# Split-precision matmul order on the tensor engine: first gate projection of the merge phase and first query projection

A Trainium2 kernel in raw Bass, reviewed for correctness before it was run.

## The reference

~~~python
import jax, jax.numpy as jnp
from jax import lax
import numpy as np
D_MODEL = 1024
BATCH = 1
SEQ = 512
DEPTH = 1
RMS_EPS = 1e-6
N_MOD = 6
POOL_WINDOWS = (2, 4, 8, 16)
POOL_WIDTH = D_MODEL // 2
POOL_GROUP = POOL_WIDTH // len(POOL_WINDOWS)
MLA_HEADS = 8
QK_NOPE = D_MODEL // 16
QK_ROPE = D_MODEL // 32
V_HEAD = D_MODEL // 16
Q_LORA = D_MODEL // 4
KV_LORA = D_MODEL // 8
ROPE_THETA = 10000.0
Q_BLOCK = 128
MLA_WIDTH = MLA_HEADS * V_HEAD
IN_WIDTH = POOL_WIDTH + Q_LORA + KV_LORA + QK_ROPE + 2 * D_MODEL
PEER_HEADS = 8
PEER_KEYS = 128
PEER_EXPERTS = PEER_KEYS * PEER_KEYS
PEER_QUERY = 256
PEER_TOPK = 16
PEER_CHUNK = 128
kernel_name = "hybrid_pool_mla_peer_block"
def rmsnorm(x, gain):
    xf = x.astype(jnp.float32)
    y = xf * lax.rsqrt(jnp.mean(xf * xf, axis=-1, keepdims=True) + RMS_EPS)
    return (y * gain.astype(jnp.float32)).astype(x.dtype)
def rope_tables(seq, dtype):
    pos = jnp.arange(seq, dtype=jnp.float32)
    inv = 1.0 / (ROPE_THETA ** (jnp.arange(0, QK_ROPE, 2, dtype=jnp.float32) / QK_ROPE))
    ang = pos[:, None] * inv[None, :]
    ang = jnp.concatenate([ang, ang], axis=-1)
    return jnp.cos(ang).astype(dtype), jnp.sin(ang).astype(dtype)
def apply_rope(x, cos, sin):
    half = x.shape[-1] // 2
    rot = jnp.concatenate([-x[..., half:], x[..., :half]], axis=-1)
    return x * cos + rot * sin
def multiscale_pool(xp, w_group, scale):
    b, s, _ = xp.shape
    ng = len(POOL_WINDOWS)
    xg = xp.reshape(b, s, ng, POOL_GROUP).astype(jnp.float32)
    csp = jnp.concatenate([jnp.zeros((b, 1, ng, POOL_GROUP), jnp.float32),
                           jnp.cumsum(xg, axis=1)], axis=1)
    t = jnp.arange(s)
    pooled = []
    for g, w in enumerate(POOL_WINDOWS):
        upper = csp[:, 1:, g]
        lower = jnp.concatenate([jnp.zeros((b, w - 1, POOL_GROUP), jnp.float32),
                                 csp[:, :s - w + 1, g]], axis=1)
        count = jnp.minimum(t + 1, w).astype(jnp.float32)[None, :, None]
        pooled.append((upper - lower) / count)
    mixed = (jnp.stack(pooled, axis=2) - xg).astype(xp.dtype)
    mixed = jnp.einsum('bsgc,gcd->bsgd', mixed, w_group)
    return mixed.reshape(b, s, POOL_WIDTH) * scale
def causal_block_attention(q_nope, q_rope, k_nope, k_rope, v):
    s = q_nope.shape[1]
    sm_scale = (QK_NOPE + QK_ROPE) ** -0.5
    outs = []
    for i in range(s // Q_BLOCK):
        q0, q1 = i * Q_BLOCK, (i + 1) * Q_BLOCK
        sc = (jnp.einsum('bqhd,bkhd->bhqk', q_nope[:, q0:q1], k_nope[:, :q1])
              + jnp.einsum('bqhd,bkd->bhqk', q_rope[:, q0:q1], k_rope[:, :q1]))
        sc = sc.astype(jnp.float32) * sm_scale
        qpos = q0 + jnp.arange(Q_BLOCK)[:, None]
        kpos = jnp.arange(q1)[None, :]
        sc = jnp.where(kpos <= qpos, sc, -jnp.inf)
        p = jax.nn.softmax(sc, axis=-1).astype(v.dtype)
        outs.append(jnp.einsum('bhqk,bkhd->bqhd', p, v[:, :q1]))
    return jnp.concatenate(outs, axis=1)
def latent_attention(q_lat, kv_lat, k_rope, g_q_lat, w_q_up, g_kv_lat, w_kv_up):
    b, s, _ = q_lat.shape
    cos, sin = rope_tables(s, q_lat.dtype)
    q = (rmsnorm(q_lat, g_q_lat) @ w_q_up).reshape(b, s, MLA_HEADS, QK_NOPE + QK_ROPE)
    kv = (rmsnorm(kv_lat, g_kv_lat) @ w_kv_up).reshape(b, s, MLA_HEADS, QK_NOPE + V_HEAD)
    q_nope = q[..., :QK_NOPE]
    q_rope = apply_rope(q[..., QK_NOPE:], cos[:, None, :], sin[:, None, :])
    k_nope, v = kv[..., :QK_NOPE], kv[..., QK_NOPE:]
    k_rope = apply_rope(k_rope, cos, sin)
    o = causal_block_attention(q_nope, q_rope, k_nope, k_rope, v)
    return o.reshape(b, s, MLA_WIDTH)
def peer(xn, w_query, sub_keys1, sub_keys2, expert_u, expert_v):
    b, s, d = xn.shape
    half = PEER_QUERY // 2
    q = (xn @ w_query).reshape(b, s, PEER_HEADS, PEER_QUERY)
    s1 = jnp.einsum('bshd,hkd->bshk', q[..., :half], sub_keys1)
    s2 = jnp.einsum('bshd,hkd->bshk', q[..., half:], sub_keys2)
    v1, i1 = lax.top_k(s1, PEER_TOPK)
    v2, i2 = lax.top_k(s2, PEER_TOPK)
    cand = (v1[..., :, None] + v2[..., None, :]).reshape(b, s, PEER_HEADS, PEER_TOPK * PEER_TOPK)
    sc, ci = lax.top_k(cand, PEER_TOPK)
    eidx = (jnp.take_along_axis(i1, ci // PEER_TOPK, axis=-1) * PEER_KEYS
            + jnp.take_along_axis(i2, ci % PEER_TOPK, axis=-1))
    gate = jax.nn.softmax(sc.astype(jnp.float32), axis=-1).astype(xn.dtype)
    n_chunks = (b * s) // PEER_CHUNK
    xs = xn.reshape(n_chunks, PEER_CHUNK, d)
    es = eidx.reshape(n_chunks, PEER_CHUNK, PEER_HEADS, PEER_TOPK)
    gs = gate.reshape(n_chunks, PEER_CHUNK, PEER_HEADS, PEER_TOPK)
    def chunk(args):
        xc, ec, gc = args
        act = jnp.einsum('cd,chkd->chk', xc, expert_u[ec])
        w = gc * jax.nn.gelu(act)
        return jnp.einsum('chk,chkd->cd', w, expert_v[ec])
    y = lax.map(chunk, (xs, es, gs))
    return y.reshape(b, s, d)
def setup_inputs(seed: int = 0) -> dict:
    key = jax.random.key(seed)
    ks = jax.random.split(key, 24)
    L, D = DEPTH, D_MODEL
    def nrm(k, shape, scale):
        return jax.random.normal(k, shape, jnp.float32) * scale
    def gain(k, shape):
        return 1.0 + nrm(k, shape, 0.01)
    return {
        "x": nrm(ks[0], (BATCH, SEQ, D), 1.0),
        "c": nrm(ks[1], (BATCH, D), 1.0),
        "w_ada": nrm(ks[2], (L, D, N_MOD * D), 0.5 * D ** -0.5),
        "b_ada": nrm(ks[3], (L, N_MOD * D), 0.01),
        "g_pre1": gain(ks[4], (L, D)),
        "g_post1": gain(ks[5], (L, D)),
        "w_in": nrm(ks[6], (L, D, IN_WIDTH), D ** -0.5),
        "w_pool_group": nrm(ks[7], (L, len(POOL_WINDOWS), POOL_GROUP, POOL_GROUP), POOL_GROUP ** -0.5),
        "pool_scale": 1.0 + nrm(ks[8], (L, POOL_WIDTH), 0.1),
        "w_pool_o": nrm(ks[9], (L, POOL_WIDTH, D), POOL_WIDTH ** -0.5),
        "g_q_lat": gain(ks[10], (L, Q_LORA)),
        "w_q_up": nrm(ks[11], (L, Q_LORA, MLA_HEADS * (QK_NOPE + QK_ROPE)), Q_LORA ** -0.5),
        "g_kv_lat": gain(ks[12], (L, KV_LORA)),
        "w_kv_up": nrm(ks[13], (L, KV_LORA, MLA_HEADS * (QK_NOPE + V_HEAD)), KV_LORA ** -0.5),
        "w_mla_o": nrm(ks[14], (L, MLA_WIDTH, D), MLA_WIDTH ** -0.5),
        "w_out": nrm(ks[15], (L, D, D), D ** -0.5),
        "g_pre2": gain(ks[16], (L, D)),
        "g_post2": gain(ks[17], (L, D)),
        "w_query": nrm(ks[18], (L, D, PEER_HEADS * PEER_QUERY), D ** -0.5),
        "sub_keys1": nrm(ks[19], (L, PEER_HEADS, PEER_KEYS, PEER_QUERY // 2), (PEER_QUERY // 2) ** -0.5),
        "sub_keys2": nrm(ks[20], (L, PEER_HEADS, PEER_KEYS, PEER_QUERY // 2), (PEER_QUERY // 2) ** -0.5),
        "expert_u": nrm(ks[21], (L, PEER_EXPERTS, D), D ** -0.5),
        "expert_v": nrm(ks[22], (L, PEER_EXPERTS, D), 0.1),
    }
def reference(x, c, w_ada, b_ada, g_pre1, g_post1, w_in, w_pool_group, pool_scale, w_pool_o,
              g_q_lat, w_q_up, g_kv_lat, w_kv_up, w_mla_o, w_out, g_pre2, g_post2,
              w_query, sub_keys1, sub_keys2, expert_u, expert_v):
    h = x
    split_at = np.cumsum([POOL_WIDTH, Q_LORA, KV_LORA, QK_ROPE, D_MODEL]).tolist()
    for l in range(DEPTH):
        mod = jax.nn.silu(c) @ w_ada[l] + b_ada[l]
        shift1, scale1, gate1, shift2, scale2, gate2 = jnp.split(mod[:, None, :], N_MOD, axis=-1)
        xn = rmsnorm(h, g_pre1[l]) * (1.0 + scale1) + shift1
        proj = xn @ w_in[l]
        x_pool, q_lat, kv_lat, k_rope, gate_a, gate_b = jnp.split(proj, split_at, axis=-1)
        y_pool = multiscale_pool(x_pool, w_pool_group[l], pool_scale[l]) @ w_pool_o[l]
        y_mla = latent_attention(q_lat, kv_lat, k_rope, g_q_lat[l], w_q_up[l],
                                 g_kv_lat[l], w_kv_up[l]) @ w_mla_o[l]
        merged = jax.nn.sigmoid(gate_a) * y_pool + jax.nn.sigmoid(gate_b) * y_mla
        h = h + gate1 * rmsnorm(merged @ w_out[l], g_post1[l])
        xn2 = rmsnorm(h, g_pre2[l]) * (1.0 + scale2) + shift2
        y2 = peer(xn2, w_query[l], sub_keys1[l], sub_keys2[l], expert_u[l], expert_v[l])
        h = h + gate2 * rmsnorm(y2, g_post2[l])
    return h
_drawn_inputs = setup_inputs
def setup_inputs(seed=0):
    import zlib
    import numpy as np
    out = dict(_drawn_inputs(seed))
    spreads = {}
    factors = {'g_pre1': 3.284, 'g_post1': 3.279, 'g_q_lat': 8.0, 'g_kv_lat': 6.67, 'g_post2': 8.0}
    for name, (base, spread) in spreads.items():
        noise = np.random.default_rng([zlib.crc32(name.encode()), seed]).standard_normal(out[name].shape)
        drawn = base * np.exp(spread * noise) if base else spread * noise
        out[name] = __import__('jax').numpy.asarray(drawn.astype(out[name].dtype))
    for name, factor in factors.items():
        out[name] = (out[name] * factor).astype(out[name].dtype)
    return out
~~~

## The kernel before

This version passed the check below.

Parts that the change does not touch are left out, as marked.

~~~python
from contextlib import ExitStack
import concourse.bass as bass
from concourse import mybir
F32 = mybir.dt.float32
F32R = mybir.dt.float32r
BF16 = mybir.dt.bfloat16
U32 = mybir.dt.uint32
ALU = mybir.AluOpType
ACT = mybir.ActivationFunctionType
AX_X = mybir.AxisListType.X
P = 128
SEQ, D = 512, 1024
NT, ND = SEQ // P, D // P
HALF = 512
POOL_G = 4
Q_LORA, KV_LORA, ROPE = 256, 128, 32
LAT = Q_LORA + KV_LORA + ROPE
HEADS, NOPE, VH = 8, 64, 64
QK = NOPE + ROPE
SM_SCALE = float(QK) ** -0.5
EPS = 1e-6
RH, TOPK, KEYS = 8, 16, 128
SIDES = 2 * RH
NEG = -3.0e38
KH = 2
ADA_FIRST, ADA_ATT, ADA_MERGE = 4, 4, 4
W_IN = 0
W_MERGE = W_IN + 2 * KH
W_OUT = W_MERGE + 2 * 6
W_QUERY = W_OUT + 2 * KH
N_W = W_QUERY + 4 * KH
RING = 3
STREAM = [("A", 0), ("A", 1), ("W", W_IN), ("A", 2), ("A", 3), ("A", 4), ("A", 5), ("A", 6), ("W", W_IN + 1), ("A", 7)]
# ... lines 34 to 39 left out
PLACE = {block: j for j, block in enumerate(STREAM)}
SHIFT1, SCALE1, GATE1, SHIFT2, SCALE2, GATE2 = range(6)
CHUNKS = [(SCALE1, 0), (SHIFT1, 0), (SCALE1, 1), (SHIFT1, 1)]
CHUNKS += [(vec, half) for vec in (GATE1, SHIFT2, SCALE2, GATE2) for half in range(2)]
PAIRS = KEYS // 2
QUADS = 4
TURNS = P // (4 * QUADS)
E_FIRST, E_BETWEEN, E_BESIDE, E_TAIL = 6, 4, TURNS // 2, 6
GOUT = 8
EARLY = E_FIRST + (NT - 1) * E_BETWEEN + NT * E_BESIDE + E_TAIL
FULL = PAIRS - EARLY
OUT_ORDER = [(0, 0), (1, 0), (0, 1), (2, 0), (1, 1), (3, 0), (2, 1), (3, 1)]
OUT_DONE = [max(OUT_ORDER.index((i, c)) for c in range(2)) + 1 for i in range(NT)]
UNITS = NT * HEADS
YJ = NT * 2
YB = 4
def build(nc, x, c_col, b_ada, g_pre1, g_post1, g_pre2, g_post2, g_q, g_kv, wstream, w_q_up, w_kv_up,
          w_group, pool_scale, keys, pool_band, rope_cos, rope_sin, ident_in, mask_in, iota_in,
          expert_u, expert_v, out):
    g_scratch = nc.dram_tensor("g_scratch", (KEYS, KEYS, SEQ), F32, kind="Internal").ap()
    h_scratch = nc.dram_tensor("h_scratch", (P, NT * D), F32, kind="Internal").ap()
    act_scratch = nc.dram_tensor("act_scratch", (EARLY, P, 2 * SEQ), F32, kind="Internal").ap()
    base = (nc.sbuf_base + 31) // 32 * 32
    ctx = ExitStack()
    with ctx:
        def sem(name):
            return ctx.enter_context(nc.semaphore(name))
        def at(name, kb, shape, dt=F32):
            return nc.alloc_sbuf_tensor_at(name, shape, dt, offset=base + int(kb * 1024))
        bank = [ctx.enter_context(nc.psum_tensor(f"bank{i}", [P, HALF], F32)) for i in range(8)]
# ... lines 70 to 84 left out
        QT = at("QT", 98, [QK, HEADS, SEQ])
        KT = at("KT", 114, [QK, HEADS, SEQ])
# ... lines 87 to 257 left out
        freed = []
        def two(signal, value):
            halves = sum(1 for x in freed if x[0] is s_half)
            freed.extend([(s_half, halves + 1), (signal, value)])
# ... lines 262 to 273 left out
        SCORE_BANK = (0, 1, 6)
        ADA_BANK = [4, 5, 6, 7] + [7] * ADA_ATT + [4, 5, 6, 7]
        ATT_ADA = 4 * KH + 1
        STEPS = UNITS + 6
        block = ctx.enter_context(nc.Block())
        @block.sync
        def _(sp):
# ... lines 281 to 297 left out
            for j, (kind, b) in enumerate(STREAM):
                if j >= RING:
                    k0, b0 = STREAM[j - RING]
                    sp.wait_ge(s_ada if k0 == "A" else s_wlo2, b0 + 1)
                sp.dma_start(ring[:, j % RING, :, :], wstream[j].rearrange("p (k n) -> p k n", k=4)
                             ).then_inc(s_ring[j % RING], 16)
# ... lines 304 to 397 left out
        def _(pool):
            nc.gpsimd.memset(ones[:], 1.0)
            nc.gpsimd.memset(mod[:, 0:2, :], 0.0).then_inc(s_zero, 1)
            def low_weight(b):
                pool.wait_ge(s_whi2, b + 1)
                nc.gpsimd.tensor_tensor(w2[:, b % 2, 1, :, :], ring[:, PLACE["W", b] % RING, :, :],
                                        w2[:, b % 2, 0, :, :].bitcast(F32), ALU.subtract).then_inc(s_wlo2, 1)
            for b in range(N_W):
                if b == W_MERGE:
# ... lines 407 to 452 left out
        def _(act):
# ... lines 454 to 456 left out
            def high_weight(b):
                j = PLACE["W", b]
                act.wait_ge(s_ring[j % RING], 16 * (j // RING + 1))
                if b >= 2:
                    act.wait_ge(*freed[b - 2])
                a.activation(w2[:, b % 2, 0, :, :], ring[:, j % RING, :, :], ACT.Copy).then_inc(s_whi2, 1)
            def high_x(i, n, b0):
                act.wait_ge(s_xtr, n)
                for b in range(2):
                    last = a.activation(xh[:, 4 * b:4 * b + 4, i * P:(i + 1) * P],
                                        bank[b0 + b][:].rearrange("p (k t) -> p k t", k=4), ACT.Copy)
                last.then_inc(s_xT, 1)
            act.wait_ge(s_x, 16 * (NT + 1))
            for i in range(NT):
# ... lines 471 to 485 left out
            def high_x1(d):
                act.wait_ge(s_xm, d + 1)
                a.activation(xh[:, d, :], xT[:, d, :], ACT.Copy).then_inc(s_x1h, 1)
            act.wait_ge(s_r1, 1)
            scale_x(0)
# ... lines 491 to 572 left out
            for c in range(2):
                for g in range(2):
                    high_weight(b)
                    for i in range(NT):
                        act.wait_ge(s_gp, NT * (2 * c + g) + i + 1)
                        if c and g == 0:
                            act.wait_ge(s_mg, i + 1)
# ... lines 580 to 595 left out
            def out_rows(i):
                act.wait_ge(s_z, OUT_DONE[i])
                for c in range(2):
                    last = a.activation(zz[:, i, c * HALF:(c + 1) * HALF], bank[4 * c + i][:], ACT.Copy)
                last.then_inc(s_zs, 1)
                act.wait_ge(s_zs, i + 1)
# ... lines 602 to 643 left out
            def early_tile(n, s, e, loads, stored):
                if e == 0 and stored is not None:
                    act.wait_ge(s_spill[s], stored)
                gelu(n * 2 + e, s, e)
                high_u(n * 2 + (e + 2), 1 - s, e, loads)
            def early_pair(it16, n, s, n0):
                for e in range(2):
                    early_tile(n, s, e, it16 + 8 * n0 + (16 if s == 0 else 32), it16 + 8 * n0)
            def early_pairs(n0, count):
                with act.Fori(0, count // 2) as it:
                    for s in range(2):
                        early_pair(it * 16, it * 2 + (n0 + s), s, n0)
            for n in range(2):
                for e in range(2):
                    early_tile(n, n, e, 16 if n == 0 else 32, None)
            def picks_exp(i):
                act.wait_ge(s_bv, i + 1)
# ... lines 661 to 665 left out
            for i in range(NT):
                if i == 0:
                    a.sem_inc(s_gev, QUADS)
                else:
                    act.wait_ge(s_gout, 16 * GOUT * i)
                with act.Fori(0, E_BESIDE // 2) as it:
                    for s in range(2):
                        for e in range(2):
                            early_tile(it * 2 + (n0 + s), s, e, it * 16 + (8 * n0 + (16 if s == 0 else 32)),
                                       it * 16 + 8 * n0)
                            turn = 2 * s + e
# ... lines 677 to 683 left out
                if i + 1 < NT:
# ... lines 685 to 687 left out
                    n0 += E_BETWEEN
                else:
                    early_pairs(n0, E_TAIL)
            def high_v(j, s, loads):
# ... lines 692 to 697 left out
            def full_pair(j, s, loads_u, loads_v, passed):
# ... lines 699 to 703 left out
                if passed is None:
                    high_v(0, 0, 16)
                else:
                    act.wait_ge(s_y, passed)
                high_v(j + 1, 1 - s, loads_v)
# ... lines 709 to 715 left out
            with act.Fori(0, EARLY // 2 - 1) as it:
                for s in range(2):
# ... lines 718 to 720 left out
                    act.wait_ge(s_y, j * YJ)
                    high_v(j + 1, 1 - s, it * 16 + (8 * FULL + (16 if s == 0 else 32)))
            for e in range(2):
                high_w(PAIRS - 2, 0, e)
# ... lines 725 to 734 left out
        def _(dve):
            v = nc.vector
            count = [0]
            def link(ins):
                count[0] += 1
                ins.then_inc(s_chain, 1)
                dve.wait_ge(s_chain, count[0])
            def rstd(col, n, width, stage, signal=None):
                dve.wait_ge(s_sq, stage)
                for k, w in enumerate(width):
                    last = v.tensor_scalar(stat[:, col + n * k:col + n * (k + 1)], stat[:, col + n * k:col + n * (k + 1)],
                                           1.0 / w, EPS, ALU.mult, ALU.add)
# ... lines 747 to 749 left out
                last = v.reciprocal(stat[:, col:col + m], stat[:, col:col + m])
                if signal is None:
                    link(last)
                else:
                    last.then_inc(signal, 1)
            def scaled(o, rows, r, g):
                return v.scalar_tensor_tensor(o, rows, r, g, ALU.mult, ALU.mult)
            dve.wait_ge(s_sig_c, 1)
            link(v.tensor_tensor(csm[:, 1, :], csm[:, 0, :], csm[:, 1, :], ALU.mult))
            before = []
            def ada_piece(i, k):
                q, kh = divmod(i, KH)
                vec, half = CHUNKS[q]
                j = PLACE["A", i]
                m = mod[:, vec, half * HALF:(half + 1) * HALF]
                if k == 0:
                    dve.wait_ge(s_ring[j % RING], 16 * (j // RING + 1))
                if before:
                    dve.wait_ge(*before.pop())
                last = v.scalar_tensor_tensor(m, ring[:, j % RING, k, :],
                                              csm[:, 1, 4 * kh + k:4 * kh + k + 1], m, ALU.mult, ALU.add)
                if k < 3:
                    count[0] += 1
                    last.then_inc(s_chain, 1)
                    before.append((s_chain, count[0]))
                else:
                    last.then_inc(s_ada, 1)
                    before.append((s_ada, i + 1))
# ... lines 778 to 780 left out
            def ada_column(q):
# ... lines 782 to 785 left out
                if vec == SCALE1:
                    v.scalar_tensor_tensor(mcol[:, 0, cols], p, 1.0, gcol[:, cols], ALU.add, ALU.mult
                                           ).then_inc(s_mod, 1)
                else:
                    v.tensor_copy(mcol[:, 1, cols], p).then_inc(s_mod, 1)
            def ada_back(q):
                dve.wait_ge(s_adp, q + 1)
                vec, half = CHUNKS[q]
                cols = slice(half * HALF, (half + 1) * HALF)
                m, p = mod[:, vec, cols], bank[ADA_BANK[q]][:]
                if vec == SCALE2:
                    last = v.scalar_tensor_tensor(m, p, 1.0, ga[:, 0, cols], ALU.add, ALU.mult)
                elif vec in (GATE1, GATE2):
                    last = v.tensor_tensor(m, p, ga[:, 1, cols], ALU.mult)
                else:
                    last = v.tensor_copy(m, p)
                last.then_inc(s_mod, 1)
            def low_x(i, n, b0):
                dve.wait_ge(s_xT, n)
                for b in range(2):
                    k = slice(4 * b, 4 * b + 4)
                    last = v.tensor_tensor(xl[:, k, i * P:(i + 1) * P],
                                           bank[b0 + b][:].rearrange("p (k t) -> p k t", k=4),
                                           xh[:, k, i * P:(i + 1) * P].bitcast(F32), ALU.subtract)
                last.then_inc(s_xl, 1)
            dve.wait_ge(s_bias, 16)
            def low_x1(d):
                dve.wait_ge(s_x1h, d + 1)
                v.tensor_tensor(xl[:, d, :], xT[:, d, :], xh[:, d, :].bitcast(F32), ALU.subtract).then_inc(s_x1l, 1)
            ada_block(0)
            rstd(SS1, NT, [D], 1, s_r1)
            for c in range(2):
                for i in range(1 if c == 0 else 2 * KH + 2, 2 * KH * (c + 1)):
                    ada_block(i)
                if c == 0:
# ... lines 821 to 824 left out
                if c == 0:
                    dve.wait_ge(s_xraw, NT)
                else:
                    dve.wait_ge(s_x1l, ND // 2)
                for d in range(4 * c, 4 * c + 4):
                    v.tensor_scalar(xT[:, d, :], xT[:, d, :], mcol[:, 0, d:d + 1], mcol[:, 1, d:d + 1],
                                    ALU.mult, ALU.add).then_inc(s_xm, 1)
                    if c == 0:
                        for n in range(2 * d, 2 * d + 2):
                            ada_piece(2 * KH + n // 4, n % 4)
                    elif d > 4:
                        low_x1(d - 1)
# ... lines 837 to 860 left out
            HR = ROPE // 2
            def rotate(rows, i, nh):
                def tab(t, lo, hi):
                    return t[:, i:i + 1, lo:hi].to_broadcast([P, nh, hi - lo])
                t1, t2 = rtmp[:, 0, 0:nh, :], rtmp[:, 1, 0:nh, :]
                v.tensor_tensor(t1, rows, tab(rcos, 0, ROPE), ALU.mult)
                v.tensor_tensor(t2[:, :, 0:HR], rows[:, :, HR:ROPE], tab(rsin, 0, HR), ALU.mult)
                link(v.tensor_tensor(t2[:, :, HR:ROPE], rows[:, :, 0:HR], tab(rsin, HR, ROPE), ALU.mult))
                return v.tensor_tensor(rows, t1, t2, ALU.add)
            def kv_rows(i):
                dve.wait_ge(s_kvup, i + 1)
# ... lines 872 to 898 left out
            for u in range(STEPS):
                if u < UNITS:
# ... lines 901 to 905 left out
                    v.tensor_reduce(nmax[:, u:u + 1], b[:, 0:(i + 1) * P], AX_X, ALU.max,
                                    negate=True).then_inc(s_max, 1)
                if u < 4 * KH * ADA_ATT:
                    ada_piece(KH * ADA_FIRST + u // 4, u % 4)
                if u >= ATT_ADA + 2 and (u - ATT_ADA - 2) % (4 * KH) == 0:
                    ada_back(ADA_FIRST + (u - ATT_ADA - 2) // (4 * KH))
                if u >= HEADS + 2 and (u - HEADS - 2) % HEADS == 0:
                    i = (u - HEADS - 2) // HEADS
                    dve.wait_ge(s_exp, HEADS * (i + 1))
# ... lines 915 to 918 left out
                    v.tensor_tensor(osb[:], bank[4 + i % 2][:].rearrange("p (h n) -> p h n", h=HEADS),
                                    rinv[:, 8 * i:8 * i + 8].unsqueeze(2).to_broadcast([P, HEADS, VH]),
                                    ALU.mult).then_inc(s_o, 1)
                if u >= HEADS + 4 and (u - HEADS - 4) % HEADS == 0:
                    i = (u - HEADS - 4) // HEADS
                    dve.wait_ge(s_oTh, i + 1)
                    v.tensor_tensor(oT[:, 1, :, i * P:(i + 1) * P], bank[4 + i % 2][:].rearrange("p (k t) -> p k t", k=4),
                                    oT[:, 0, :, i * P:(i + 1) * P].bitcast(F32), ALU.subtract).then_inc(s_oT, 1)
            dve.wait_ge(s_bias, 48)
            a0 = KH * (ADA_FIRST + ADA_ATT)
            for c in range(2):
                for _ in range(4 - c):
                    ada_block(a0)
                    a0 += 1
                for g, s in ((0, s_ya), (1, s_yb)):
                    for i in range(NT):
# ... lines 935 to 938 left out
                        if g == 0:
                            last.then_inc(s_yad, 1)
                        else:
                            link(last)
                            dve.wait_ge(s_yad, NT * c + i + 1)
                            v.tensor_tensor(sg[:, c, i, :], sg[:, c, i, :], r, ALU.add).then_inc(s_mg, 1)
                    if c == 0 and g == 0:
                        ada_block(a0)
                        a0 += 1
# ... lines 948 to 1003 left out
            def spread(t, dim):
                return t.unsqueeze(dim).to_broadcast([P, RH, TOPK, TOPK])
            for i in range(NT):
                if i:
# ... lines 1008 to 1031 left out
                with dve.Fori(0, E_BESIDE // 2) as it:
                    for turn in range(4):
                        for q in range(QUADS):
                            dve.wait_ge(s_gmm, it * (4 * QUADS) + ((i * TURNS + turn) * QUADS + q + 1))
                            for t in range(4):
                                def col(r):
                                    return picksT[:, r, bass.ds(it * (16 * QUADS) +
                                                                (i * P + (turn * QUADS + q) * 4 + t), 1)]
                                v.tensor_scalar(hot[:, q, t, 0, :], iota[:], col(1), None, ALU.is_equal)
# ... lines 1041 to 1061 left out
            def adder(j):
                def add(r):
                    dve.wait_ge(s_y, j * YJ + (r + 1))
                    o = yacc[:, r // 2, (r % 2) * HALF:(r % 2 + 1) * HALF]
                    v.tensor_tensor(o, bank[r % YB][:], o, ALU.add).then_inc(s_yd, 1)
                return add
            dve.wait_ge(s_gmm, QUADS * (1 + NT * TURNS))
            link(v.memset(yacc[:], 0.0))
# ... lines 1070 to 1079 left out
            def scale_y(i, cols=slice(0, D)):
                return scaled(yacc[:, i, cols], yacc[:, i, cols], stat[:, SSY + i:SSY + i + 1], mod[:, GATE2, cols])
            for i in range(NT):
                for r in range(2 * i, 2 * i + 2):
                    adder(PAIRS - 1)(r)
                if i:
                    rstd_row(SSY + i - 1)
                    scale_y(i - 1).then_inc(s_ys, 1)
            rstd_row(SSY + NT - 1)
            dve.wait_ge(s_hin, 16)
            for c in range(2):
                cols = slice(c * HALF, (c + 1) * HALF)
                link(scale_y(NT - 1, cols))
                v.tensor_tensor(h[:, NT - 1, cols], h[:, NT - 1, cols], yacc[:, NT - 1, cols], ALU.add
                                ).then_inc(s_fin3, 1)
        @block.tensor
        def _(pe):
            def matmul(o, l, r, first, last):
                return nc.tensor.matmul(o, l, r, start=bool(first), stop=bool(last))
            def split(b):
                pe.wait_ge(s_wlo2, b + 1)
            PASSES = ((0, 0), (0, 1), (1, 0))
            def ada_sum(q):
                pe.wait_ge(s_ada, KH * (q + 1))
                vec, half = CHUNKS[q]
                m = mod[:, vec, half * HALF:(half + 1) * HALF]
                matmul(bank[ADA_BANK[q]][:], ones[:], m, True, True).then_inc(s_adp, 1)
            def ada_sum_columns(q):
                pe.wait_ge(s_ada, KH * (q + 1))
                vec, half = CHUNKS[q]
                for k in range(4):
                    col = half * HALF + k * P
                    last = matmul(bank[ADA_BANK[q]][:, 4 * q + k:4 * q + k + 1], mod[:, vec, col:col + P],
                                  ones[:, 0:1], True, True)
                last.then_inc(s_adp, 1)
            def transpose_rows(rows, banks):
                for k in range(ND):
                    last = nc.tensor.transpose(bank[banks + k // 4][:, (k % 4) * P:(k % 4 + 1) * P], rows(k), ident[:])
                return last
            def row_blocks(rows):
                return lambda k: rows[:, k * P:(k + 1) * P]
            pe.wait_ge(s_x, 16 * (NT + 1))
            for i in range(NT):
                pe.wait_ge(s_xs, i + 1)
                transpose_rows(row_blocks(xrow[:, i % 2, :]), 2 * i).then_inc(s_x1tr, 1)
            def project(b0, banks, signal, n=HALF):
                for kh in range(KH):
                    split(b0 + kh)
                    for i in range(NT):
                        for k in range(4):
                            for r, (xp, wp) in enumerate(PASSES):
                                last = matmul(bank[banks + i][:, 0:n],
                                              (xl if xp else xh)[:, 4 * kh + k, i * P:(i + 1) * P],
                                              w2[:, (b0 + kh) % 2, wp, k, 0:n], kh + k + r == 0,
                                              kh and k == 3 and r == 2)
                        if kh:
                            last.then_inc(signal, 1)
                    if not kh:
                        last.then_inc(s_half, 1)
            pe.wait_ge(s_zero, 1)
            pe.wait_ge(s_xraw, NT)
            for kh in range(KH):
                for q in range(2 * kh, 2 * kh + 2):
                    ada_sum_columns(q)
                split(W_IN + kh)
                for k in range(4):
                    pe.wait_ge(s_x1l, 4 * kh + k + 1)
                    for i in range(NT):
                        for r, (xp, wp) in enumerate(PASSES):
                            last = matmul(bank[i][:], (xl if xp else xh)[:, 4 * kh + k, i * P:(i + 1) * P],
                                          w2[:, kh, wp, k, :], kh + k + r == 0, kh and k == 3 and r == 2)
                        if kh and k == 3:
                            last.then_inc(s_xp, 1)
                if not kh:
                    last.then_inc(s_half, 1)
            project(W_IN + KH, 4, s_lp, LAT)
            pe.wait_ge(s_xps, NT)
            pe.wait_ge(s_pool_in, 48)
            def pool(g):
                if g >= 2:
                    pe.wait_ge(s_mx, g - 1)
                for i in range(NT):
                    o = bank[g % 2][:, i * P:(i + 1) * P]
                    last = matmul(o, xpool[:, i, g * P:(g + 1) * P], band[:, 0 if i == 0 else 1, g, :], True, i == 0)
                    if i:
                        last = matmul(o, xpool[:, i - 1, g * P:(g + 1) * P], band[:, 2, g, :], False, True)
                last.then_inc(s_mxp, 1)
            def group_map(g):
                pe.wait_ge(s_mx, g + 1)
                if g >= 2:
                    pe.wait_ge(s_ypT, g - 1)
                matmul(bank[2 + g % 2][:], wgr[:, g, :], mx[:, g % 2, :], True, True).then_inc(s_yp, 1)
            pool(0)
            for g in range(POOL_G):
                if g + 1 < POOL_G:
                    pool(g + 1)
                group_map(g)
            for i in range(NT):
                pe.wait_ge(s_ln, i + 1)
                for k in range(3):
# ... lines 1180 to 1183 left out
            def lift(i):
# ... lines 1185 to 1195 left out
                for b in range(2):
                    last = matmul(bank[2 + b][:], latT[:, 2, tok], wkvu[:, b * HALF:(b + 1) * HALF], True, True)
                last.then_inc(s_kvup, 1)
            def turn(i):
                pe.wait_ge(s_rot, i + 1)
                if i:
                    pe.wait_ge(s_QT, i)
                else:
                    pe.wait_ge(s_latT, NT)
                for hd in range(HEADS):
# ... lines 1206 to 1217 left out
                    lift(i + 1)
                turn(i)
            pe.wait_ge(s_QT, NT)
            pe.wait_ge(s_KT, NT)
            for u in range(STEPS):
                if u >= ATT_ADA and (u - ATT_ADA) % (4 * KH) == 0:
                    q = ADA_FIRST + (u - ATT_ADA) // (4 * KH)
                    if q > ADA_FIRST:
                        pe.wait_ge(s_mod, q)
                    ada_sum(q)
                if u < UNITS:
                    i, hd = divmod(u, HEADS)
                    if u >= 3:
                        pe.wait_ge(s_exp, u - 2)
                    matmul(bank[SCORE_BANK[u % 3]][:, 0:(i + 1) * P], QT[:, hd, i * P:(i + 1) * P],
                           KT[:, hd, 0:(i + 1) * P], True, True).then_inc(s_sc, 1)
                w = u - 2
                if 0 <= w < UNITS:
                    pe.wait_ge(s_exp, w + 1)
                    if w >= 2:
                        pe.wait_ge(s_prT, w - 1)
                    for k in range(w // HEADS + 1):
                        last = nc.tensor.transpose(bank[2 + w % 2][:, k * P:(k + 1) * P],
                                                   pr[:, w % 2, k * P:(k + 1) * P], ident[:])
                    last.then_inc(s_ptr, 1)
                w = u - 3
                if 0 <= w < UNITS:
                    i, hd = divmod(w, HEADS)
                    pe.wait_ge(s_prT, w + 1)
                    if hd == 0 and i >= 2:
                        pe.wait_ge(s_oT, i - 1)
                    for k in range(i + 1):
                        last = matmul(bank[4 + i % 2][:, hd * VH:(hd + 1) * VH], prT[:, w % 2, k, :], vv[:, k, hd, :],
                                      k == 0, k == i)
                    last.then_inc(s_pv, 1)
                if u >= HEADS + 3 and (u - HEADS - 3) % HEADS == 0:
                    i = (u - HEADS - 3) // HEADS
                    pe.wait_ge(s_o, i + 1)
                    for k in range(4):
                        last = nc.tensor.transpose(bank[4 + i % 2][:, k * P:(k + 1) * P],
                                                   osb[:, 2 * k:2 * k + 2, :].rearrange("p h n -> p (h n)"), ident[:])
                    last.then_inc(s_otr, 1)
            for c in range(2):
                if c:
                    pe.wait_ge(s_yad, NT)
                project(W_MERGE + 6 * c, 0, s_gp)
                if c:
                    pe.wait_ge(s_mg, NT)
                else:
                    pe.wait_ge(s_oT, NT)
                    pe.wait_ge(s_mod, ADA_FIRST + ADA_ATT)
                project(W_MERGE + 6 * c + 2, 4, s_gp)
                for g, (src, signal) in enumerate(((ypT, s_ya), (oT, s_yb))):
                    b = W_MERGE + 6 * c + 4 + g
                    split(b)
                    for i in range(NT):
                        pe.wait_ge(s_sg, 2 * NT * c + NT * g + i + 1)
                        for k in range(4):
                            for r, (xp, wp) in enumerate(PASSES):
                                last = matmul(bank[4 * g + i][:], src[:, xp, k, i * P:(i + 1) * P],
                                              w2[:, b % 2, wp, k, :], k + r == 0, k == 3 and r == 2)
                        last.then_inc(signal, 1)
            for i in range(NT):
                pe.wait_ge(s_mg, NT + i + 1)
                if i >= 2:
                    pe.wait_ge(s_xl, i - 1)
                if i == 0:
                    pe.wait_ge(s_yad, 2 * NT)
                transpose_rows(lambda k: sg[:, k // 4, i, (k % 4) * P:(k % 4 + 1) * P], 2 * (i % 2)).then_inc(s_xtr, 1)
            for q in range(ADA_FIRST + ADA_ATT, len(CHUNKS)):
                ada_sum(q)
            pe.wait_ge(s_xl, NT)
            def out_piece(i, c, kh):
                for k in range(4):
                    for r, (xp, wp) in enumerate(PASSES):
                        last = matmul(bank[4 * c + i][:], (xl if xp else xh)[:, 4 * kh + k, i * P:(i + 1) * P],
                                      w2[:, c, wp, k, :], kh + k + r == 0, kh and k == 3 and r == 2)
                return last
            for c in range(2):
                split(W_OUT + c)
                if c:
                    pe.wait_ge(s_mod, len(CHUNKS))
                for i in range(NT):
                    last = out_piece(i, c, 0)
                last.then_inc(s_half, 1)
            for i, c in OUT_ORDER:
                if i == 0:
                    split(W_OUT + 2 + c)
                out_piece(i, c, 1).then_inc(s_z, 1)
            pe.wait_ge(s_zs, NT)
            for i in range(NT):
                pe.wait_ge(s_xn[i // 2], i % 2 + 1)
                transpose_rows(row_blocks(zz[:, i, :]), 2 * i).then_inc(s_xtr, 1)
            pe.wait_ge(s_xl, 2 * NT)
            def score(n):
                for m in range(4):
                    side = (m % 2) * RH + 2 * n + m // 2
                    pe.wait_ge(s_qT, 4 * n + m + 1)
                    if n:
                        pe.wait_ge(s_scs, 4 * (n - 1) + m + 1)
                    for i in range(NT):
                        last = matmul(bank[4 + m][:, i * P:(i + 1) * P], qT[:, m, i * P:(i + 1) * P],
                                      key_sb[:, side, :], True, True)
                    last.then_inc(s_scr, 1)
            for n in range(4):
                for kh in range(KH):
                    b = W_QUERY + KH * n + kh
                    split(b)
                    for m in range(4):
                        if n and not kh:
                            pe.wait_ge(s_qT, 4 * (n - 1) + m + 1)
                        for k in range(4):
                            for r, (xp, wp) in enumerate(PASSES):
                                last = matmul(bank[m][:], w2[:, b % 2, wp, k, m * P:(m + 1) * P],
                                              (xl if xp else xh)[:, 4 * kh + k, :], kh + k + r == 0,
                                              kh and k == 3 and r == 2)
                        if kh:
                            last.then_inc(s_q, 1)
                    if not kh:
                        last.then_inc(s_half, 1)
                if n == 0:
                    pe.wait_ge(s_key, 16)
                score(n)
            def activate(k, e):
                pe.wait_ge(s_ulo, k + 1)
                b = bank[4 + e]
                for d in range(ND):
                    matmul(b[:], u_part[:, e, 0, d, :], xh[:, d, :], d == 0, False)
                    matmul(b[:], u_part[:, e, 0, d, :], xl[:, d, :], False, False)
                    last = matmul(b[:], u_part[:, e, 1, d, :], xh[:, d, :], False, d == ND - 1)
                last.then_inc(s_act, 1)
            def early_pairs(n0, count):
                with pe.Fori(0, count // 2) as it:
                    for t in range(4):
                        activate(it * 4 + (2 * n0 + t), t % 2)
            pe.wait_ge(s_scs, SIDES)
            early_pairs(0, E_FIRST)
            n0 = E_FIRST
            for i in range(NT):
                pe.wait_ge(s_pk, i + 1)
                for r in range(3):
                    last = nc.tensor.transpose(bank[6][:, r * P:(r + 1) * P], picks[:, r, :], ident[:])
                last.then_inc(s_pkt, 1)
                if i == 0:
                    nc.tensor.sem_inc(s_gmm, QUADS)
                with pe.Fori(0, E_BESIDE // 2) as it:
                    for turn in range(4):
                        activate(it * 4 + (2 * n0 + turn), turn % 2)
                        for q in range(QUADS):
                            done = it * (4 * QUADS) + ((i * TURNS + turn) * QUADS + q + 1)
                            pe.wait_ge(s_hot, done)
                            pe.wait_ge(s_gev, done)
                            for t in range(4):
                                last = matmul(bank[q][:, t * P:(t + 1) * P], hot[:, q, t, 0, :], hot[:, q, t, 1, :],
                                              True, True)
                            last.then_inc(s_gmm, 1)
                n0 += E_BESIDE
                count = E_BETWEEN if i + 1 < NT else E_TAIL
                early_pairs(n0, count)
                n0 += count
            pe.wait_ge(s_gev, QUADS * (1 + NT * TURNS))
            def combine(j, s):
                pe.wait_ge(s_wlo, j * 2 + 2)
                pe.wait_ge(s_vlo, j * 2 + 2)
                for r in range(YJ):
                    pe.wait_ge(s_yd, j * YJ + (r + 1))
                    b = bank[r % YB]
                    tok = slice((r // 2) * P, (r // 2 + 1) * P)
                    col = slice((r % 2) * HALF, (r % 2 + 1) * HALF)
                    for e in range(2):
                        matmul(b[:], w_part[:, s, e, 0, tok], v_part[:, s, e, 0, col], e == 0, False)
                        matmul(b[:], w_part[:, s, e, 0, tok], v_part[:, s, e, 1, col], False, False)
                        last = matmul(b[:], w_part[:, s, e, 1, tok], v_part[:, s, e, 0, col], False, e == 1)
                    last.then_inc(s_y, 1)
            def activate_pair(j):
# ... lines 1393 to 1406 left out
def kernel(**inputs):
# ... lines 1408 to 1412 left out
    def blocks(w, n_chunks=None):
        rows, cols = w.shape
        b = w.reshape(rows // HALF, 4, P, cols // HALF, HALF).transpose(3, 0, 2, 1, 4)
        return b.reshape(cols // HALF, rows // HALF, P, 4 * HALF)
    def stream():
        ada = blocks(a["w_ada"][0])
        w_in = a["w_in"][0]
        pool_w = blocks(w_in[:, 0:HALF])
        lat_w = np.zeros((D, HALF), w_in.dtype)
        lat_w[:, 0:LAT] = w_in[:, HALF:HALF + LAT]
        gates = blocks(w_in[:, HALF + LAT:])
        pool_o, mla_o = blocks(a["w_pool_o"][0]), blocks(a["w_mla_o"][0])
        modulation = np.concatenate([ada[2 * vec + half] for vec, half in CHUNKS])
# ... lines 1426 to 1429 left out
        weights = np.concatenate(parts)
        return np.stack([(modulation if kind == "A" else weights)[i] for kind, i in STREAM])
    def tables():
        band = np.zeros((P, 3, POOL_G, P), f)
        for g, w in enumerate((2, 4, 8, 16)):
            for t in range(P):
                for s in range(max(0, t - w + 1), t + 1):
# ... lines 1437 to 1446 left out
        mask = np.where(np.arange(P)[None, :] <= np.arange(P)[:, None], f(0), f(-1e30)).astype(f)
        return band, cos, sin, mask
    band, cos, sin, mask = tables()
    k12 = np.concatenate([a["sub_keys1"][0], a["sub_keys2"][0]], axis=0)
# ... lines 1451 to 1467 left out
    ]
    nc = bacc.Bacc("TRN2", target_bir_lowering=False, num_devices=1)
    arrays, args = {}, []
    for name, v in ins:
        v = np.ascontiguousarray(v)
        arrays[f"in_{name}"] = v
        args.append(nc.dram_tensor(f"in_{name}", v.shape, mybir.dt.from_np(v.dtype), kind="ExternalInput").ap())
    args.append(nc.dram_tensor("out_0", (SEQ, D), F32, kind="ExternalOutput").ap())
    build(nc, *args)
    r = run_bass_kernel_spmd(nc, [arrays], core_ids=[0])
    return r.results[0]["out_0"].reshape(1, SEQ, D)
~~~

## The change

The three bf16-style passes (high×high, high×low, low×high) are reordered so that the tensor engine can start before every operand part is ready. In the first merge projection, the two passes that need only the high weight part run as soon as that part is written, and the low-weight pass follows. In the first query block, the two passes that need only the high activations run once those are written, and the low-activation pass follows when its operand arrives. The sums, banks and completion signals are meant to stay the same.

~~~diff
--- before.py
+++ after.py
@@ -1121,18 +1121,30 @@
             pe.wait_ge(s_x, 16 * (NT + 1))
             for i in range(NT):
                 pe.wait_ge(s_xs, i + 1)
                 transpose_rows(row_blocks(xrow[:, i % 2, :]), 2 * i).then_inc(s_x1tr, 1)
-            def project(b0, banks, signal, n=HALF):
-                for kh in range(KH):
+            def project(b0, banks, signal, n=HALF, low_later=False):
+                def product(kh, i, k, r, last):
+                    xp, wp = PASSES[r]
+                    return matmul(bank[banks + i][:, 0:n], (xl if xp else xh)[:, 4 * kh + k, i * P:(i + 1) * P],
+                                  w2[:, (b0 + kh) % 2, wp, k, 0:n], kh + k + r == 0, last)
+                if low_later:
+                    pe.wait_ge(s_whi2, b0 + 1)
+                    for i in range(NT):
+                        for k in range(4):
+                            for r in (0, 2):
+                                product(0, i, k, r, False)
+                    split(b0)
+                    for i in range(NT):
+                        for k in range(4):
+                            last = product(0, i, k, 1, False)
+                    last.then_inc(s_half, 1)
+                for kh in range(1 if low_later else 0, KH):
                     split(b0 + kh)
                     for i in range(NT):
                         for k in range(4):
-                            for r, (xp, wp) in enumerate(PASSES):
-                                last = matmul(bank[banks + i][:, 0:n],
-                                              (xl if xp else xh)[:, 4 * kh + k, i * P:(i + 1) * P],
-                                              w2[:, (b0 + kh) % 2, wp, k, 0:n], kh + k + r == 0,
-                                              kh and k == 3 and r == 2)
+                            for r in range(3):
+                                last = product(kh, i, k, r, kh and k == 3 and r == 2)
                         if kh:
                             last.then_inc(signal, 1)
                     if not kh:
                         last.then_inc(s_half, 1)
@@ -1259,9 +1271,9 @@
                     last.then_inc(s_otr, 1)
             for c in range(2):
                 if c:
                     pe.wait_ge(s_yad, NT)
-                project(W_MERGE + 6 * c, 0, s_gp)
+                project(W_MERGE + 6 * c, 0, s_gp, low_later=c == 0)
                 if c:
                     pe.wait_ge(s_mg, NT)
                 else:
                     pe.wait_ge(s_oT, NT)
@@ -1307,9 +1319,9 @@
             pe.wait_ge(s_zs, NT)
             for i in range(NT):
                 pe.wait_ge(s_xn[i // 2], i % 2 + 1)
                 transpose_rows(row_blocks(zz[:, i, :]), 2 * i).then_inc(s_xtr, 1)
-            pe.wait_ge(s_xl, 2 * NT)
+            pe.wait_ge(s_xT, 2 * NT)
             def score(n):
                 for m in range(4):
                     side = (m % 2) * RH + 2 * n + m // 2
                     pe.wait_ge(s_qT, 4 * n + m + 1)
@@ -1318,20 +1330,27 @@
                     for i in range(NT):
                         last = matmul(bank[4 + m][:, i * P:(i + 1) * P], qT[:, m, i * P:(i + 1) * P],
                                       key_sb[:, side, :], True, True)
                     last.then_inc(s_scr, 1)
+            def query(n, kh, m, passes):
+                for k in range(4):
+                    for r in passes:
+                        xp, wp = PASSES[r]
+                        last = matmul(bank[m][:], w2[:, (W_QUERY + KH * n + kh) % 2, wp, k, m * P:(m + 1) * P],
+                                      (xl if xp else xh)[:, 4 * kh + k, :], kh + k + r == 0,
+                                      kh and k == 3 and r == 2)
+                return last
             for n in range(4):
                 for kh in range(KH):
-                    b = W_QUERY + KH * n + kh
-                    split(b)
+                    split(W_QUERY + KH * n + kh)
+                    if n + kh == 0:
+                        for m in range(4):
+                            query(0, 0, m, (0, 1))
+                        pe.wait_ge(s_xl, 2 * NT)
                     for m in range(4):
                         if n and not kh:
                             pe.wait_ge(s_qT, 4 * (n - 1) + m + 1)
-                        for k in range(4):
-                            for r, (xp, wp) in enumerate(PASSES):
-                                last = matmul(bank[m][:], w2[:, b % 2, wp, k, m * P:(m + 1) * P],
-                                              (xl if xp else xh)[:, 4 * kh + k, :], kh + k + r == 0,
-                                              kh and k == 3 and r == 2)
+                        last = query(n, kh, m, range(3) if n + kh else (2,))
                         if kh:
                             last.then_inc(s_q, 1)
                     if not kh:
                         last.then_inc(s_half, 1)
~~~

## The check

The check is the build for the chip, then a run in the instruction-level simulator with its race detector on. The run must end, and the outputs must be finite and agree with the reference within bounds. The ways it can end:

A. it passes
B. a data race: two accesses to the same memory (SBUF, PSUM or DRAM) that nothing orders, a PSUM bank conflict among them
C. a semaphore race: a wait that different increments can meet, or an increment or clear that is not ordered with a wait and can change what the wait sees
D. deadlock or hang: instructions wait on each other for ever, whether the build finds the cycle, the simulator stops, or the run times out
E. NaN or inf turns up in an output or on the way
F. wrong values: finite, but they differ from the reference by more than the check allows
G. a read of memory that was never written or still holds another tile's data, or an access out of bounds
H. the build refuses the kernel: no space, an operand or instruction that the hardware rules do not allow, or a check of the builder such as low-precision accumulation
I. the chip stops the program with an error

## The review, before the run

**Query start, banks 0 to 3 (least trusted).** Before the query phase, `transpose_rows(row_blocks(zz[:, i, :]), 2 * i)` puts tile 0 in banks 0 and 1, tile 1 in banks 2 and 3, tile 2 in banks 4 and 5, and tile 3 in banks 6 and 7.

Each of those banks has two readers:
- ACT's `high_x` copies the bank into `xh` and raises `s_xT`.
- DVE's `low_x` waits on `s_xT`, reads the same bank again in `v.tensor_tensor(xl[...], bank[b0 + b]..., xh..., ALU.subtract)`, and raises `s_xl`.

The old `pe.wait_ge(s_xl, 2 * NT)` therefore did two jobs. It made `xl` ready, and it released the banks from DVE.

The new code waits for `s_xT` ≥ 8, then `split(W_QUERY)`. It then issues `query(0, 0, m, (0, 1))` for m = 0..3, which writes banks 0 to 3 with `start` at k = 0, r = 0. The wait for `s_xl` ≥ 8 comes only after these writes.

The writes need `s_xl` ≥ NT + 2 = 6, meaning `low_x` of tiles 0 and 1 is done. `s_xT` = 8 proves only that ACT has finished. The shown `high_x` waits on `s_xtr` and never on `s_xl`.

Other paths that could order DVE's reads before these writes:
- `split(W_QUERY)` means Pool's `low_weight(20)`, after ACT's `high_weight(20)`, after `freed[18]`. From the visible code that is output-projection progress and carries nothing from the second `low_x` round.
- `s_xn[1]` would help only if DVE ran `low_x(0)` and `low_x(1)` before the row work behind tiles 2 and 3. Those DVE lines are not shown. Two separate `s_xn` semaphores suggest two producing engines, and a plain loop of `low_x` after the row work is the likelier form.

By rough timing, ACT needs about 1.1 µs per tile and DVE about 1.3 µs. DVE has then probably left banks 0 to 3 when `s_xT` reaches 8, and values may be right. Timing is not an order, and the race detector would report it. The Trainium skill's PSUM page also says that a TensorE write and a VectorE read of one bank and quadrant must be kept apart by semaphore.

**Query arithmetic.** Passes (0, 1) then (2,) over k = 0..3 cover all twelve products of kh = 0. Only `kh + k + r == 0` starts a group. `stop` falls on kh = 1, k = 3, r = 2. Later (n, kh) use `range(3)`. `s_half` and `s_q` counts are unchanged. `xl` is read only after `s_xl` ≥ 8. Safe.

**Merge projection, weights.** With b0 = 4, `pe.wait_ge(s_whi2, 5)` covers `w2[:, 0, 0]`. PASSES 0 and 2 have wp = 0; pass 1 has wp = 1 and comes after `split(4)`. Pool writes `w2[:, 0, 1]` meanwhile, which is disjoint from what PE reads. Pool and PE both read the high part, which is harmless. Safe.

**Merge projection, banks 0 to 3.** PE no longer waits for Pool first, but its own attention loop has already waited for `s_exp` ≥ 32 (readers of score banks 0 and 1) and `s_prT` ≥ 32 (readers of banks 2 and 3). Pool cannot touch PSUM. Safe.

**Merge projection, operands.** `xh` and `xl` were ordered by the earlier `s_x1l` waits. Safe.

**Counts.** `low_later` raises `s_half` once, after the last low pass, and the loop then starts at kh = 1, so there is still one increment per projection. `freed` keeps its meaning: the buffer is released only after all twelve products per tile. Safe.

**Accumulation.** Each bank gets one `start`, at kh = k = r = 0, covering all n columns. The groups stay open in four separate banks, as before. Safe.

**Deadlock.** Every changed wait is weaker than or equal to an old one. The remaining `s_xl` wait depends on `low_x`, which needs only `s_xT`. No cycle.

**Numerics.** Only the order of fp32 accumulation changes.

Chances: A 0.33, B 0.60, C 0.01, D 0.01, E 0.01, F 0.02, G 0.01, H 0.005, I 0.005.

Forecast: B.

## The result

The version failed with a data race.

~~~text
PsumBankConflict: PSUM bank conflict (core 0): PE WRITE(bank0) and the earlier DVE READ(bank0) both use PSUM bank 0, partitions 0-31, and nothing orders them: the earlier instruction is DVE instruction #345 and engine PE is only synchronized with DVE instructions through #344. Two engines may not access one 2048-byte PSUM bank within the same 32-partition quadrant at the same time, reads included and whether or not their bytes overlap (here partitions 0-127 on DVE and 0-127 on PE): the bank is one single-ported RAM per partition and the hardware does not arbitrate. On trn2 the NEFF runs to completion and NRT reports TRAINIUM_NC_ERROR_TYPE_PSUM_COLLISION (NRT_EXEC_COMPLETED_WITH_ERR, code 1004), a colliding read can return corrupted data and a colliding Activation or DVE write is mostly dropped; measured for every pairing of a PE write, an Activation read or write and a DVE read or write in one block, clean across quadrants and across banks. Order the two with a semaphore wait, or put them on different banks. (neuron-cc's scheduler fences such pairs, in a pass concourse does not run; Tile serializes the accesses to each PSUM bank.)
Prior Instruction I-3831 : DVE TensorTensor wait:S[xT_ready]>=5 out=[dt.float32r@xl_60_set:[[4096, 128], [512, 4], [1, 128]]] in=[dt.float32@bank0_set:[[512, 128], [1, 512]], dt.float32@xh_59_set:[[4096, 128], [512, 4], [1, 128]]] op=AluOpType.subtract 
Current Instruction I-11977 :  PE Matmult wait:S[weight_low]>=21 out=[dt.float32@bank0_set:[[512, 128], [1, 512]]] in=[dt.float32r@xh_59_set:[[4096, 128], [1, 512]], dt.float32r@w2_62_set:[[8192, 128], [1, 128]]] start_tensor_calc=True stop_tensor_calc=False tile_size=(128, 128) tile_position=(0, 0) 
~~~

## The repair

A later version passed the same check. Against the failing version:

~~~diff
--- before.py
+++ after.py
@@ -1338,18 +1338,19 @@
                         last = matmul(bank[m][:], w2[:, (W_QUERY + KH * n + kh) % 2, wp, k, m * P:(m + 1) * P],
                                       (xl if xp else xh)[:, 4 * kh + k, :], kh + k + r == 0,
                                       kh and k == 3 and r == 2)
                 return last
             for n in range(4):
                 for kh in range(KH):
                     split(W_QUERY + KH * n + kh)
                     if n + kh == 0:
                         for m in range(4):
+                            pe.wait_ge(s_xl, NT + m // 2 + 1)
                             query(0, 0, m, (0, 1))
                         pe.wait_ge(s_xl, 2 * NT)
                     for m in range(4):
                         if n and not kh:
                             pe.wait_ge(s_qT, 4 * (n - 1) + m + 1)
                         last = query(n, kh, m, range(3) if n + kh else (2,))
                         if kh:
                             last.then_inc(s_q, 1)
                     if not kh:
~~~

## Why

**The fault.** The change replaces `pe.wait_ge(s_xl, 2 * NT)` with `pe.wait_ge(s_xT, 2 * NT)`. It moves the `s_xl` wait behind four new calls, `query(0, 0, m, (0, 1))` for m = 0..3. Those calls write banks 0 to 3.

The same banks still hold transposed activations. `transpose_rows(row_blocks(zz[:, i, :]), 2 * i)` puts tile 0 in banks 0 and 1 and tile 1 in banks 2 and 3. Each bank has two readers. ACT's `high_x` copies it to `xh` and raises `s_xT`. Then DVE's `low_x` waits on `s_xT`, reads the bank again for `ALU.subtract`, and raises `s_xl`.

So `s_xT` = 8 says that ACT has finished and `xh` is ready. It does not say that DVE's `low_x` has read the banks. The old wait both made `xl` ready and released the banks; the change treated it only as readiness of `xl`.

**The message, counted out.** The first round of `high_x` and `low_x`, after the merge, gives `s_xT` and `s_xl` NT = 4 increments each; PE waits there with `pe.wait_ge(s_xl, NT)`. DVE's reported instruction waits for `xT_ready` ≥ 5, which is the first tile of the second round. It reads `bank0` into four chunks of `xl`, so it is `low_x` of tile 0 with b = 0.

The reported PE instruction waits for `weight_low` ≥ 21. `W_QUERY` is 0 + 4 + 12 + 4 = 20, so this is `split(W_QUERY)`, which waits for 20 + 1. It has `start_tensor_calc=True` and writes 128 partitions by 512 columns of `bank0`: m = 0, k = 0, r = 0 of the new call.

PE is synchronized with DVE only through #344, and the read is #345. Nothing that PE had waited for, directly or through another engine, reached past the instruction just before that read. In particular, neither `s_xn`, `s_xT` nor the weight chain covers it.

The message names bank 0 only. By the code, banks 1, 2 and 3 lacked the same order; a version with only one of them guarded was not run.

**The repair.** The one added line is `pe.wait_ge(s_xl, NT + m // 2 + 1)`. For m = 0 and 1 it waits for 5, the end of `low_x` of tile 0, which covers banks 0 and 1. For m = 2 and 3 it waits for 6, the end of tile 1, which covers banks 2 and 3. `low_x` puts its increment on the second of its two reads, and `s_xl` counts tiles in order, so each value releases a pair of banks.

This is a cure. It adds the missing wait between the DVE read and the PE write, with the semaphore that the reader itself raises. It also keeps part of the early start, since PE no longer waits for `low_x` of tiles 2 and 3 before the first two passes.

The later `pe.wait_ge(s_xl, 2 * NT)` stays. It protects the reads of `xl` in pass 2, and the writes to banks 4 to 7 in `score`, which come after it.

**What is not at fault.** `low_later` in `project`, the helper `query`, and the new pass order are unchanged in the version that passed. The wait on `s_xT` also stays, and is right for what it does: `xh` must be complete for all tokens.

**Not settled.** The run does not show whether the two accesses overlapped in time in the simulator, or whether any value came out wrong. The DVE and ACT lines that call `low_x` and `high_x` are left out above, so what #344 is cannot be told.

## On a chip

It can do harm on a chip: the Trainium skill's page "PSUM — Partial Sum Buffer" says that a TensorE write and a VectorE read of one bank and quadrant at once raise PSUM_COLLISION, status 1004, and that the colliding read mostly returns wrong data, which here would go into `xl`. If PE wrote the bank wholly before DVE read it, `xl` would be wrong without a collision; this follows from the code. Whether either happens depends on how far DVE lags ACT and when the weight is ready, which nothing above measures.

## The review in hindsight

The review named the fault and the letter. The step that decided it was to ask what the removed wait had been doing: "The old `pe.wait_ge(s_xl, 2 * NT)` therefore did two jobs. It made `xl` ready, and it released the banks from DVE." From there it mapped tiles to banks through `2 * i` and worked out that banks 0 to 3 need `s_xl` ≥ 6. Those are the counts that the repair uses, split as 5 for banks 0 and 1 and 6 for banks 2 and 3.

It then looked for an indirect order through the weight chain and through `s_xn`. The second could not be closed from the visible lines, and the review said so and kept a third of its chance for a pass. The tool's "only synchronized with DVE instructions through #344" closes it: no such path reached the read.

It also kept timing apart from order. Its estimate that DVE had probably left the banks was not used as a reason to pass. No real flaw shows.

## What to carry to other kernels

When a wait is weakened or moved later so that work can start earlier, list everything the old wait ordered, including the operand it made ready and the buffers whose last reader raises that semaphore. A PSUM bank that two engines evacuate is free only when both have finished reading it; the signal of the first reader is not enough. If only some banks are needed early, wait for the count that releases each of those banks, check that the semaphore counts them in that order, and keep the full wait before the operand is read and the other banks are written.
